# A change to a kernel

A Trainium2 kernel in raw Bass. Each change is traced through the code before it is run; then its result is given, and at the end why.

## The inputs

From the reference program:

~~~python
D_MODEL = 2048
BATCH = 1
SEQ = 256
DEPTH = 1
MEM_LEN = 256
A_HEAD_DIM = 128
A_HEADS = D_MODEL // 256
A_KV_HEADS = A_HEADS // 4
A_GROUP = A_HEADS // A_KV_HEADS
WINDOW = 128
BLOCK = 128
N_BUCKETS = 32
MAX_DISTANCE = 128
B_HEADS = D_MODEL // 512
B_KEY_DIM = 64
B_VAL_DIM = 128
GATE_RANK = 16
GATE_TAU = 16.0
GLA_CHUNK = 16
C_WIDTH = D_MODEL // 4
C_BLOCKS = 4
C_BLOCK_DIM = C_WIDTH // C_BLOCKS
CONV_WIDTH = 4
CONV_LEFT = 2
LRU_C = 8.0
X_HEADS = 4
X_HEAD_DIM = D_MODEL // X_HEADS
D_FF = 4 * D_MODEL
EPS = 1e-6
NEG_INF = -1e30
A_Q = A_HEADS * A_HEAD_DIM
A_KV = A_KV_HEADS * A_HEAD_DIM
B_QK = B_HEADS * B_KEY_DIM
B_V = B_HEADS * B_VAL_DIM
SPLIT_SIZES = (A_Q, A_KV, A_KV, B_QK, B_QK, B_V, B_V, GATE_RANK, GATE_RANK, C_WIDTH, C_WIDTH)
D_IN = sum(SPLIT_SIZES)
D_MIX = A_Q + B_V + C_WIDTH
kernel_name = 'hymba_style_parallel_hybrid_encoder'
~~~

The reference program's inputs, by name, type and shape:

~~~text
x: float32 [1, 256, 2048]
mem: float32 [1, 256, 2048]
rel_bias: float32 [32, 8]
w_in: float32 [1, 2048, 4128]
w_out: float32 [1, 2048, 2048]
attn_sink: float32 [1, 8]
gla_w2_f: float32 [1, 16, 256]
gla_b2_f: float32 [1, 256]
gla_w2_b: float32 [1, 16, 256]
gla_b2_b: float32 [1, 256]
gla_norm: float32 [1, 512]
conv_w: float32 [1, 4, 512]
conv_b: float32 [1, 512]
lru_wa: float32 [1, 2, 4, 128, 128]
lru_ba: float32 [1, 2, 512]
lru_wx: float32 [1, 2, 4, 128, 128]
lru_bx: float32 [1, 2, 512]
lru_lambda: float32 [1, 2, 512]
xq: float32 [1, 2048, 2048]
xk: float32 [1, 2048, 2048]
xv: float32 [1, 2048, 2048]
xo: float32 [1, 2048, 2048]
w_up: float32 [1, 2048, 8192]
w_down: float32 [1, 8192, 2048]
norm_mix_pre: float32 [1, 2048]
norm_mix_post: float32 [1, 2048]
norm_mem: float32 [1, 2048]
norm_x_pre: float32 [1, 2048]
norm_x_post: float32 [1, 2048]
norm_ff_pre: float32 [1, 2048]
norm_ff_post: float32 [1, 2048]
~~~

## The kernel

This version passes the check below. Parts that the changes do not touch are left out, as marked.

~~~python
import math
from contextlib import ExitStack
import numpy as np
import concourse.bass as bass
from concourse import mybir
F32 = mybir.dt.float32
F32R = mybir.dt.float32r
U8 = mybir.dt.uint8
ALU = mybir.AluOpType
ACT = mybir.ActivationFunctionType
AX_X = mybir.AxisListType.X
P = 128
SEQ = 256
MEM = 256
D = 2048
D_IN = 4128
D_FF = 8192
TT = SEQ // P
KC = D // P
NB = 512
UPB = KC // 2
RING = 4
SETS = 4
EPS = 1e-6
A_HEADS, A_KV, A_DIM, WINDOW, N_BUCKETS = 8, 2, 128, 128, 32
B_HEADS, B_KEY, B_VAL, RANK, TAU = 4, 64, 128, 16, 16.0
C_BLKS, TAPS, CONV_LEFT, LRU_C = 4, 4, 2, 8.0
# ... lines 28 to 37 stand in the diff
                  ("gla_b2_f", 2), ("gla_b2_b", 2)):
    ROWS[_name] = (_at, _n)
    _at += _n
# ... lines 41 to 43 left out
def block_chunk(u):
    v = u - UPB * BLK_XO
    if 0 <= v < 2 * UPB:
        early = UPB - 2
        if v < 2 * early:
            return BLK_XO + v // early, v % early
# ... lines 50 to 55 stand in the diff
    ident = np.eye(P, dtype=np.float32)
    rel = np.arange(REL) - (SEQ - 1)
    n = np.abs(rel)
# ... lines 59 to 67 left out
def build_program(nc, t, out):
    ctx = ExitStack()
    with ctx:
        def sb(name, shape, dt=F32):
            return ctx.enter_context(nc.sbuf_tensor(name, shape, dt))
        def sem(name):
            return ctx.enter_context(nc.semaphore(name))
        XAh, XAl = sb("XAh", [P, KC, SEQ], F32R), sb("XAl", [P, KC, SEQ], F32R)
        XBh, XBl = sb("XBh", [P, KC, SEQ], F32R), sb("XBl", [P, KC, SEQ], F32R)
        raw = sb("raw", [P, RING, 2, NB])
        whi, wlo = sb("whi", [P, SETS, 2, NB], F32R), sb("wlo", [P, SETS, 2, NB], F32R)
        stage = sb("stage", [P, 2, TT, NB])
        KTr = sb("KTr", [P, KC * MEM])
        Vr = sb("Vr", [P, TT * D])
        M = sb("M", [P, 11264])
        Abuf = sb("Abuf", [P, 2048])
        ident = sb("ident", [P, P])
# ... lines 85 to 87 left out
        sm = sb("sm", [P, 64])
# ... lines 89 to 98 left out
        x_in = view(KTr, 0, TT, D)
        gate_w = view(KTr, 0, 2, 2 * C_BLKS, P)
        bias = view(KTr, 0, A_HEADS, SEQ + P)
        KT = view(KTr, 0, KC, MEM)
# ... lines 103 to 105 left out
        Vt = view(Vr, 0, TT, D)
# ... lines 107 to 121 left out
        X, Y, gain = view(M, 0, TT, D), view(M, 4096, TT, D), view(M, 8192, D)
# ... lines 123 to 126 left out
        ssq0, sd0, rs0 = sm[:, 0:4], sm[:, 4:8], sm[:, 8:12]
        ssp = sm[:, 12:20].rearrange("p (t n) -> p t n", t=TT)
        vp, sp_, rp = sm[:, 20:22], sm[:, 22:24], sm[:, 24:26]
# ... lines 130 to 134 left out
        def col(name, i):
            return prm[:, ROWS[name][0] + i:ROWS[name][0] + i + 1]
        gp = ctx.enter_context(nc.psum_tensor("gp", [P, 2, TT, NB], F32))
        tp = ctx.enter_context(nc.psum_tensor("tp", [P, 4, NB], F32))
        tpair = tp[:, :, :].rearrange("p (a b) (c n) -> p a (b c) n", a=2, c=2)
        toep = nc.dram_tensor("toep", [P * A_HEADS * REL], F32, kind="Internal").ap()
        raw_landed = [sem(f"raw_landed{i}") for i in range(RING)]
# ... lines 142 to 154 stand in the diff
        wz_hi, wz_lo, z_mm, z_ready, zT_mm, zT_ready = (sem(n) for n in ("wz_hi", "wz_lo", "z_mm", "z_ready", "zT_mm", "zT_ready"))
        ssq_done, var_done, sd_done, rs_done = sem("ssq_done"), sem("var_done"), sem("sd_done"), sem("rs_done")
        blk_T, blk_copied = sem("blk_T"), sem("blk_copied")
        blk_half = sem("blk_half")
        lam_u, lam_e, lam_done = sem("lam_u"), sem("lam_e"), sem("lam_done")
# ... lines 160 to 164 left out
        b_decay, b_prod, b_zero, b_mm, b_AT = (sem(n) for n in ("b_decay", "b_prod", "b_zero", "b_mm", "b_AT"))
        b_sums, b_cross = sem("b_sums"), sem("b_cross")
        b_o, b_sq, b_var, b_sd, b_norm, b_silu, b_T, ob_hi, ob_lo = (sem(n) for n in ("b_o", "b_sq", "b_var", "b_sd", "b_norm", "b_silu", "b_T", "ob_hi", "ob_lo"))
        n_var, n_sd, n_x, n_T, n_hi, n_lo, n_ssq, n_var2, n_sd2 = (sem(n) for n in ("n_var", "n_sd", "n_x", "n_T", "n_hi", "n_lo", "n_ssq", "n_var2", "n_sd2"))
        q_T, q_copied, q_copied2, x_scores, x_max, x_exp, x_prob, x_T, x_PT, x_pv, x_hi, x_lo = (sem(n) for n in (
# ... lines 170 to 175 stand in the diff
            def load_unit(w, row, column, u):
                sp.dma_start(raw[:, u % RING], w[bass.ds(row, 2 * P), bass.ds(column, NB)]
                             .rearrange("(k p) n -> p k n", p=P)).then_inc(raw_landed[u % RING], 16)
            def load_block(w, b, row, column):
                for c in range(UPB):
                    if not (isinstance(b, int) and UPB * b + c < RING):
                        sp.wait_ge(lo_ready, UPB * b + c - RING + 1)
# ... lines 183 to 201 stand in the diff
                load_unit(t["xo"], 2 * P * c, (b - BLK_XO) * NB, u)
            with sp.Fori(2, D // NB) as n:
                load_block(t["xo"], BLK_XO + n, 0, n * NB)
            with sp.Fori(0, QUARTERS) as q:
                for n in range(4):
# ... lines 207 to 217 stand in the diff
                pool.dma_start(Abuf[at:at + n, 0:P], t[name].rearrange("(r c) -> r c", c=P)).then_inc(rows_landed, 16)
            pool.dma_start(wz_raw, t["w_in"][:, COL_Z:COL_Z + 32].rearrange("(k p) n -> p k n", p=P)).then_inc(wz_landed, 16)
            pool.dma_start(onehot, t["onehot"]).then_inc(rel_landed, 16)
# ... lines 221 to 252 left out
            pool.dma_start(X, t["x"].rearrange("(t p) d -> p t d", p=P)).then_inc(x_again, 16)
            pool.dma_start(gain, t["norm_mix_post"].partition_broadcast(P)).then_inc(gain_landed, 16)
            pool.wait_ge(blk_evac, BLK_OUT + 4)
# ... lines 256 to 263 stand in the diff
                if c == 0 and not (isinstance(b, int) and b < 2):
                    pe.wait_ge(blk_evac, b - 1)
                pe.wait_ge(lo_ready, u + 1)
                st = (u if isinstance(u, int) else c) % SETS
                for kk in range(2):
                    kc = 2 * c + kk
                    for tok in range(TT):
                        xh, xl = Xh[:, kc, tok * P:(tok + 1) * P], Xl[:, kc, tok * P:(tok + 1) * P]
                        o = gp[:, par, tok, :]
                        pe.matmul(o, xh, whi[:, st, kk, :], start=(kc == 0), stop=False)
                        pe.matmul(o, xh, wlo[:, st, kk, :], start=False, stop=False)
                        mm = pe.matmul(o, xl, whi[:, st, kk, :], start=False, stop=(kc == KC - 1))
                mm.then_inc(unit_done, 1)
            def transpose_block(src, pair, done, chunks=4):
                for i in range(chunks):
# ... lines 279 to 295 stand in the diff
                for tok in range(TT):
                    for kc in range(KC):
                        wh, wl = (w[:, :, :].rearrange("p a b -> p (a b)")[:, kc * 32:(kc + 1) * 32] for w in (XBh, XBl))
                        xh, xl = XAh[:, kc, tok * P:(tok + 1) * P], XAl[:, kc, tok * P:(tok + 1) * P]
                        pe.matmul(tp[:, tok, 0:32], xh, wh, start=(kc == 0), stop=False)
                        pe.matmul(tp[:, tok, 0:32], xh, wl, start=False, stop=False)
                        mm = pe.matmul(tp[:, tok, 0:32], xl, wh, start=False, stop=(kc == KC - 1))
# ... lines 303 to 373 left out
            def cross_scores(n):
# ... lines 375 to 378 left out
                for tok in range(TT):
                    for f in range(4):
                        mm = pe.matmul(tp[:, 2, tok * MEM:(tok + 1) * MEM], qx[:, f, tok * P:(tok + 1) * P], KT[:, 4 * n + f, :],
                                       start=(f == 0), stop=(f == 3))
                mm.then_inc(x_scores, 1)
            def cross_transpose(n):
                pe.wait_ge(x_prob, 2 * (n + 1))
                for mt in range(2):
                    for tok in range(TT):
                        mm = pe.transpose(tp[:, 3, mt * SEQ + tok * P:mt * SEQ + (tok + 1) * P], Px[:, tok, mt * P:(mt + 1) * P], ident[:, :])
                mm.then_inc(x_T, 1)
            def cross_pv(n):
                pe.wait_ge(x_PT, n + 1)
                for f in range(4):
                    for mt in range(2):
# ... lines 394 to 408 stand in the diff
                    pe.wait_ge(xT_lo, 2 * c + 2)
                elif u == UPB * BLK_K:
                    pe.wait_ge(mT_lo, KC)
                elif u == U_OUT:
                    pe.wait_ge(oa_lo, 2)
                    pe.wait_ge(ob_lo, 4)
# ... lines 415 to 432 stand in the diff
                    z_product()
                if u == 8:
                    pe.wait_ge(rel_landed, 32)
                    pe.matmul(tp[0:A_HEADS, 2, 0:REL], rel_tab[:, :], onehot, start=True, stop=True).then_inc(rel_mm, 1)
# ... lines 437 to 498 left out
                for n in range(X_HEADS):
                    u0 = U_Q + UPB * n
                    if u == u0 + 9:
# ... lines 502 to 505 left out
                        transpose_block(stage[:, n % 2], 0, q_T)
                    if u == u0 + 10:
                        cross_scores(n)
                    if u == u0 + 13:
# ... lines 510 to 525 stand in the diff
                        pe.wait_ge(h_sq, 4 * q + m + 1)
# ... lines 527 to 532 stand in the diff
                act.wait_ge(raw_landed[slot % RING], landed)
                if not (isinstance(u, int) and u < SETS):
                    act.wait_ge(unit_done, u - SETS + 1)
                nc.scalar.copy(whi[:, slot % SETS], raw[:, slot % RING]).then_inc(hi_ready, 1)
            def chunk_hi(pair, Xh, kc0, gname, done):
# ... lines 538 to 552 stand in the diff
                    act.wait_ge(n_ssq, 2 * k + tok)
                nc.scalar.activation(stage[:, :, :, :].rearrange("p a b n -> p (a b n)"), X[:, tok, :], ACT.Square,
                                     accum_out=ssn[:, tok:tok + 1]).then_inc(n_ssq, 1)
            def next_root(k):
                act.wait_ge(n_var2, k + 1)
                nc.scalar.activation(vn, vn, ACT.Sqrt).then_inc(n_sd2, 1)
            def block_square(b, n, k):
                act.wait_ge(unit_done, block_end(b))
# ... lines 561 to 584 stand in the diff
                    nc.scalar.activation(stage[:, :, :, :].rearrange("p a b n -> p (a b n)"), src, ACT.Square,
                                         accum_out=ssq0[:, i:i + 1]).then_inc(ssq_done, 1)
                if u == 9:
                    act.wait_ge(var_done, 1)
                    nc.scalar.activation(sd0, sd0, ACT.Sqrt).then_inc(sd_done, 1)
# ... lines 590 to 690 left out
                for j in range(6):
                    if u == 8 * j + 14:
                        act.wait_ge(blk_T, j + 1)
                        dst = (cx, cy, kT, qT[:, 0:4], qT[:, 4:8], bqk)[j]
                        nc.scalar.copy(dst[:, 0:2, :], tpair[:, 0, 0:2, :]).then_inc(blk_half, 1)
                for j, at in enumerate((88, 91, 94, 102)):
                    if u == at:
                        act.wait_ge(blk_T, 7 + j)
                        nc.scalar.copy(KT[:, 4 * j:4 * j + 2, :], tpair[:, 1, 0:2, :]).then_inc(blk_half, 1)
                for n in range(4):
                    if u == U_OUT + UPB * n + 11:
# ... lines 702 to 714 stand in the diff
                    u0 = U_Q + UPB * n
                    if u == u0 + 13:
                        act.wait_ge(q_T, n + 1)
                        nc.scalar.copy(qx[:, 0:2, :], tpair[:, 0, 0:2, :]).then_inc(q_copied, 1)
                    if u == u0 + 15:
                        act.wait_ge(x_max, n + 1)
                        for tok in range(TT):
                            nc.scalar.activation(Px[:, tok, :], tp[:, 2, tok * MEM:(tok + 1) * MEM], ACT.Exp,
                                                 bias=nm[:, tok:tok + 1], accum_out=den[:, tok:tok + 1]).then_inc(x_exp, 1)
# ... lines 724 to 740 stand in the diff
                            act.wait_ge(blk_evac, BLK_MLP + 8 * q + n + 1)
# ... lines 742 to 753 stand in the diff
                                         accum_out=ssp[:, tok, n:n + 1]).then_inc(y_sq, 1)
            with act.Fori(0, QUARTERS - 1) as q:
                quarter(q, False)
            quarter(QUARTERS - 1, True)
# ... lines 758 to 763 stand in the diff
            def own(ins):
                steps[0] += 1
                ins.then_inc(dve_step, 1)
                dve.wait_ge(dve_step, steps[0])
            def lo(u, slot):
                dve.wait_ge(hi_ready, u + 1)
                nc.vector.tensor_tensor(wlo[:, slot % SETS], raw[:, slot % RING], whi[:, slot % SETS].bitcast(F32), ALU.subtract) \
                    .then_inc(lo_ready, 1)
            def chunk_lo(pair, Xh, Xl, kc0, gname, hi_sem, hi_base, done):
                for i in range(4):
                    if i % 2 == 0:
                        dve.wait_ge(hi_sem, hi_base + i + 2)
                    nc.vector.scalar_tensor_tensor(out=Xl[:, kc0 + i, :], in0=tpair[:, pair, i, :], scalar=col(gname, kc0 + i),
                                                   in1=Xh[:, kc0 + i, :].bitcast(F32), op0=ALU.mult, op1=ALU.subtract).then_inc(done, 1)
            def evac(b, dst, scale, lo_col=0, hi_col=NB, done=True):
                dve.wait_ge(unit_done, block_end(b))
                for tok in range(TT):
                    ins = nc.vector.tensor_scalar(dst[:, tok, :], gp[:, b % 2, tok, lo_col:hi_col], scale[:, tok:tok + 1], None, ALU.mult)
                if done:
                    ins.then_inc(blk_evac, 1)
            def gain_block(b, n, k):
# ... lines 785 to 816 stand in the diff
            def next_rsqrt(k):
                dve.wait_ge(n_sd2, k + 1)
                own(nc.vector.reciprocal(rn, vn))
                if k == 0:
# ... lines 821 to 833 stand in the diff
                if u == 8:
                    dve.wait_ge(prm_T, 2)
                    nc.vector.tensor_copy(prm[:, KC:N_ROWS], tp[:, 0, KC:N_ROWS]).then_inc(prm_ready, 1)
                    dve.wait_ge(prm_ready, 2)
# ... lines 838 to 844 stand in the diff
                    dve.wait_ge(sd_done, 1)
                    own(nc.vector.reciprocal(rs0, sd0))
                    own(nc.vector.tensor_scalar(rbq, rs0[:, 0:2], B_KEY ** -0.5, None, ALU.mult))
# ... lines 848 to 1033 left out
                if u == 99:
                    for i in range(4):
                        if i % 2 == 0:
                            dve.wait_ge(ob_hi, i + 2)
                        nc.vector.scalar_tensor_tensor(out=XAl[:, 8 + i, :], in0=tpair[:, 0, i, :], scalar=col("gla_norm", i),
                                                       in1=XAh[:, 8 + i, :].bitcast(F32), op0=ALU.mult, op1=ALU.subtract).then_inc(ob_lo, 1)
                for j, at in enumerate((88, 91, 94, 102)):
                    if u == UPB * (BLK_K + j) + 11:
                        dve.wait_ge(blk_T, 5 + j)
                        evac(BLK_K + j, stage[:, j % 2], rs0[:, 2:4])
# ... lines 1044 to 1062 stand in the diff
                for n in range(X_HEADS):
                    u0 = U_Q + UPB * n
                    if u == u0 + 11:
# ... lines 1066 to 1081 left out
                    if u == u0 + 18:
                        dve.wait_ge(x_T, n + 1)
                        nc.vector.tensor_copy(PTx, tp[:, 3, :].rearrange("p (m n) -> p m n", m=2)).then_inc(x_PT, 1)
                    if u == u0 + 20:
# ... lines 1086 to 1103 stand in the diff
                        if c == UPB * n + 11:
                            dve.wait_ge(unit_done, UPB * (b + n + 1))
                            for tok in range(TT):
                                ins = nc.vector.tensor_scalar(stage[:, n % 2, tok, :], gp[:, n % 2, tok, :], rn[:, tok:tok + 1], 0.0, ALU.mult, ALU.max)
# ... lines 1108 to 1114 stand in the diff
                            add_down(b + 4 + n, n)
                        if last and c == 4 * UPB + UPB * n + 13:
                            final_gain(n)
            def add_down(b, n):
                dve.wait_ge(unit_done, UPB * (b + 1))
                for tok in range(TT):
                    ins = nc.vector.tensor_tensor(Y[:, tok, NB * n:NB * (n + 1)], gp[:, n % 2, tok, :], Y[:, tok, NB * n:NB * (n + 1)], ALU.add)
                ins.then_inc(blk_evac, 1)
                dve.wait_ge(blk_evac, b + 1)
            def final_gain(n):
                dve.wait_ge(gain_landed, 48)
                for tok in range(TT):
                    dst = Y[:, tok, NB * n:NB * (n + 1)] if n < 3 else stage[:, 1, tok, :]
                    if n < 3:
                        dve.wait_ge(y_sq, 2 * n + tok + 1)
                    ins = nc.vector.tensor_tensor(dst, Y[:, tok, NB * n:NB * (n + 1)], gain[:, NB * n:NB * (n + 1)], ALU.mult)
                own(ins)
# ... lines 1132 to 1146 stand in the diff
def kernel(**inputs):
    import concourse.bacc as bacc
    from concourse.bass_utils import run_bass_kernel_spmd
# ... lines 1150 to 1165 left out
~~~

## The check

Each version is built for the chip and then run in the instruction-level simulator with its race detector on. The run must end, and the outputs must be finite and agree with the reference within bounds. A version can fail by a data race, a semaphore race, a deadlock, NaN or inf, wrong values, a read of memory that it has not written, or a refusal by the build. The simulator fills memory that was never written with NaN and refuses most reads of bytes that still belong to an earlier tile.

## Change 1, to the kernel above

~~~diff
--- before.py
+++ after.py
@@ -28,10 +28,12 @@
 X_HEADS, X_DIM = 4, 512
 COL_AQ, COL_AK, COL_BQ, COL_BV, COL_BG, COL_Z, COL_CX, COL_CY = 0, 1024, 1536, 2048, 2560, 3072, 3104, 3616
 IN_BLOCKS = [COL_CX, COL_CY, COL_AK, COL_AQ, COL_AQ + NB, COL_BQ, COL_BV, COL_BG]
-BLK_K, BLK_V, BLK_OUT, BLK_Q, BLK_XO, BLK_MLP = 8, 12, 16, 20, 24, 28
+BLK_K, BLK_V, BLK_OUT, BLK_V_LAST, BLK_Q, BLK_XO, BLK_MLP = 8, 12, 15, 19, 20, 24, 28
 QUARTERS = 4
 U_OUT, U_Q, U_XO, U_MLP = UPB * BLK_OUT, UPB * BLK_Q, UPB * BLK_XO, UPB * BLK_MLP
 UPQ = 8 * UPB
+HALF = NB // 2
+LEAD = UPB
 ROWS, _at = {}, 0
 for _name, _n in (("norm_mix_pre", 16), ("norm_mem", 16), ("norm_x_pre", 16), ("norm_ff_pre", 16), ("gla_norm", 4),
                   ("conv_w", 16), ("conv_b", 4), ("lru_ba", 8), ("lru_bx", 8), ("lru_lambda", 8),
@@ -50,6 +52,8 @@
         v -= 2 * early
         return BLK_XO + v // 2, early + v % 2
     return u // UPB, u % UPB
+def v_block(n):
+    return BLK_V + n if n < X_HEADS - 1 else BLK_V_LAST
 def block_end(b):
     return UPB * (b + 1) - (2 if isinstance(b, int) and b == BLK_XO else 0)
 def constants():
@@ -142,13 +146,16 @@
         hi_ready, lo_ready, unit_done = sem("hi_ready"), sem("lo_ready"), sem("unit_done")
         blk_evac = sem("blk_evac")
         sq_read = sem("sq_read")
-        x_landed = [sem(f"x_landed{j}") for j in range(4)]
+        x_landed = [sem(f"x_landed{j}") for j in range(UPB)]
         mem_landed, ident_landed, rows_landed, wz_landed = (sem(n) for n in ("mem_landed", "ident_landed", "rows_landed", "wz_landed"))
         row0_landed = sem("row0_landed")
         rel_landed, masks_landed, sink_landed, w2_landed = (sem(n) for n in ("rel_landed", "masks_landed", "sink_landed", "w2_landed"))
         gatew_landed, toep_written, bias_landed = sem("gatew_landed"), sem("toep_written"), sem("bias_landed")
         x_again, gain_landed, out_stored = sem("x_again"), sem("gain_landed"), sem("out_stored")
         tab_set = sem("tab_set")
+        tok1_gained = sem("tok1_gained")
+        y_added, rp_final, y_scaled, y_sum = (sem(n) for n in ("y_added", "rp_final", "y_scaled", "y_sum"))
+        pe_warm = sem("pe_warm")
         prm_T, prm_ready, rel_mm, rel_ready = sem("prm_T"), sem("prm_ready"), sem("rel_mm"), sem("rel_ready")
         xT, xT_hi, xT_lo = sem("xT"), sem("xT_hi"), sem("xT_lo")
         mT, mT_hi, mT_lo = sem("mT"), sem("mT_hi"), sem("mT_lo")
@@ -170,6 +177,12 @@
             "q_T", "q_copied", "q_copied2", "x_scores", "x_max", "x_exp", "x_prob", "x_T", "x_PT", "x_pv", "x_hi", "x_lo"))
         y_zero, h_sq, h_T, h_hi, h_lo, y_sq, y_out = (sem(n) for n in ("y_zero", "h_sq", "h_T", "h_hi", "h_lo", "y_sq", "y_out"))
         dve_step = sem("dve_step")
+        DVE_TILES, POOL_TILES = ((0, 0), (1, 0), (2, 0), (3, 0), (3, 1)), ((0, 1), (1, 1), (2, 1))
+        out_d = out.rearrange("(t p) d -> p t d", p=P)
+        def store(engine, j, tok):
+            engine.dma_start(out_d[:, tok, NB * j:NB * (j + 1)], Y[:, tok, NB * j:NB * (j + 1)]).then_inc(out_stored, 16)
+        def half_bank(h):
+            return tpair[:, h // 2 % 2, 2 * (h % 2):2 * (h % 2) + 2, :]
         block = ctx.enter_context(nc.Block())
         @block.sync
         def _(sp):
@@ -183,19 +196,26 @@
                     load_unit(w, row + 2 * P * c, column, c)
             w_in = t["w_in"]
             x_d = t["x"].rearrange("(t p) d -> p t d", p=P)
-            sp.dma_start(ident[:, :], t["ident"]).then_inc(ident_landed, 16)
-            for j in range(4):
-                sp.dma_start(x_in[:, :, NB * j:NB * (j + 1)], x_d[:, :, NB * j:NB * (j + 1)]).then_inc(x_landed[j], 16)
-                load_unit(w_in, 2 * P * j, IN_BLOCKS[0], j)
+            def load_x(h):
+                sp.dma_start(x_in[:, :, HALF * h:HALF * (h + 1)], x_d[:, :, HALF * h:HALF * (h + 1)]).then_inc(x_landed[h], 16)
+            for u, halves in enumerate(((0,), (1,), (2, 3), (4, 5))):
+                for h in halves:
+                    load_x(h)
+                load_unit(w_in, 2 * P * u, IN_BLOCKS[0], u)
+            for h in (6, 7):
+                load_x(h)
             sp.dma_start(mem_in, t["mem"].rearrange("(t p) d -> p t d", p=P)).then_inc(mem_landed, 16)
             for c in range(RING, UPB):
                 sp.wait_ge(lo_ready, c - RING + 1)
                 load_unit(w_in, 2 * P * c, IN_BLOCKS[0], c)
             for b in range(1, 8):
                 load_block(w_in, b, 0, IN_BLOCKS[b])
-            for b0, w in ((BLK_K, t["xk"]), (BLK_V, t["xv"]), (BLK_OUT, t["w_out"]), (BLK_Q, t["xq"])):
-                with sp.Fori(0, D // NB) as n:
+            for b0, w, blocks in ((BLK_K, t["xk"], 4), (BLK_V, t["xv"], 3), (BLK_OUT, t["w_out"], 4)):
+                with sp.Fori(0, blocks) as n:
                     load_block(w, b0 + n, 0, n * NB)
+            load_block(t["xv"], BLK_V_LAST, 0, 3 * NB)
+            with sp.Fori(0, D // NB) as n:
+                load_block(t["xq"], BLK_Q + n, 0, n * NB)
             for u in range(U_XO, U_XO + 2 * UPB):
                 b, c = block_chunk(u)
                 sp.wait_ge(lo_ready, u - RING + 1)
@@ -207,11 +227,10 @@
                     load_block(t["w_up"], BLK_MLP + 8 * q + n, 0, q * D + n * NB)
                 for n in range(4):
                     load_block(t["w_down"], BLK_MLP + 8 * q + 4 + n, q * D, n * NB)
-            out_d = out.rearrange("(t p) d -> p t d", p=P)
-            for j in range(4):
-                sp.wait_ge(y_out, 2 * (j + 1))
-                sp.dma_start(out_d[:, :, NB * j:NB * (j + 1)], Y[:, :, NB * j:NB * (j + 1)]).then_inc(out_stored, 16)
-            sp.wait_ge(out_stored, 4 * 16)
+            for i, (j, tok) in enumerate(DVE_TILES):
+                sp.wait_ge(y_out, i + 1)
+                store(sp, j, tok)
+            sp.wait_ge(out_stored, (len(DVE_TILES) + len(POOL_TILES)) * 16)
         @block.gpsimd
         def _(pool):
             for name, (at, n) in list(ROWS.items())[1:]:
@@ -256,8 +275,12 @@
             pool.dma_start(gain, t["norm_x_post"].partition_broadcast(P)).then_inc(gain_landed, 16)
             pool.wait_ge(blk_evac, BLK_XO + 4)
             pool.dma_start(gain, t["norm_ff_post"].partition_broadcast(P)).then_inc(gain_landed, 16)
-            pool.wait_ge(n_x, 16)
+            pool.wait_ge(n_x, 32)
             pool.memset(Y, 0.0).then_inc(y_zero, 1)
+            for i, (j, tok) in enumerate(POOL_TILES):
+                pool.wait_ge(y_scaled, i + 1)
+                v = Y[:, tok, NB * j:NB * (j + 1)]
+                nc.gpsimd.tensor_tensor(v, v, X[:, tok, NB * j:NB * (j + 1)], ALU.add).then_inc(y_sum, 1)
         @block.tensor
         def _(pe):
             def unit(b, u, c, par, Xh, Xl):
@@ -279,17 +302,23 @@
                     for tok in range(TT):
                         mm = pe.transpose(tpair[:, pair, i, tok * P:(tok + 1) * P], src[:, tok, i * P:(i + 1) * P], ident[:, :])
                 mm.then_inc(done, 1)
-            def x_chunk(j):
-                pe.wait_ge(x_landed[j], 16)
-                if j >= 2:
-                    pe.wait_ge(xT_lo, 4 * (j - 1))
-                transpose_block(x_in[:, :, NB * j:NB * (j + 1)], j % 2, xT)
+            def transpose_half(src, h, tok, done):
+                for i in range(2):
+                    at = HALF * h + i * P
+                    mm = pe.transpose(half_bank(h)[:, i, tok * P:(tok + 1) * P], src[:, tok, at:at + P], ident[:, :])
+                if done is not None:
+                    mm.then_inc(done, 1)
+            def x_half(h):
+                pe.wait_ge(x_landed[h], 16)
+                if h >= 4:
+                    pe.wait_ge(xT_lo, 2 * (h - 3))
+                for tok in range(TT):
+                    transpose_half(x_in, h, tok, xT if tok == TT - 1 else None)
             pe.wait_ge(ident_landed, 16)
             pe.wait_ge(row0_landed, 16)
             pe.transpose(tp[:, 3, 0:KC], rows[0:KC, :], ident[0:KC, 0:KC]).then_inc(prm_T, 1)
-            x_chunk(0)
-            pe.wait_ge(prm_ready, 1)
-            x_chunk(1)
+            x_half(0)
+            x_half(1)
             def z_product():
                 pe.wait_ge(wz_lo, 1)
                 pe.wait_ge(prm_ready, 2)
@@ -394,15 +423,12 @@
                         mm = pe.matmul(tpair[:, 1, f, :], Vt[:, mt, n * X_DIM + f * P:n * X_DIM + (f + 1) * P], PTx[:, mt, :],
                                        start=(mt == 0), stop=(mt == 1))
                 mm.then_inc(x_pv, 1)
-            def next_chunk(k, j):
-                if j >= 2:
-                    pe.wait_ge(n_lo, KC * k + 4 * (j - 1))
+            def next_half(k, h):
+                if h >= 4:
+                    pe.wait_ge(n_lo, KC * k + 2 * (h - 3))
                 for tok in range(TT):
-                    pe.wait_ge(n_x, 8 * k + 2 * j + tok + 1)
-                    for i in range(4):
-                        mm = pe.transpose(tpair[:, j % 2, i, tok * P:(tok + 1) * P],
-                                          X[:, tok, NB * j + i * P:NB * j + (i + 1) * P], ident[:, :])
-                mm.then_inc(n_T, 1)
+                    pe.wait_ge(n_x, 16 * k + 2 * h + tok + 1)
+                    transpose_half(X, h, tok, n_T if tok == TT - 1 else None)
             for u in range(U_MLP):
                 b, c = block_chunk(u)
                 if b == 0:
@@ -415,18 +441,15 @@
                     pe.wait_ge(oc_lo, 1)
                 elif b in (BLK_XO, BLK_XO + 1) and c % 2 == 0:
                     pe.wait_ge(x_lo, 2 * (c // 2 + 1))
-                if u == U_Q:
-                    next_chunk(0, 0)
-                    next_chunk(0, 1)
                 if b == BLK_Q:
                     pe.wait_ge(n_lo, 2 * c + 2)
-                Xh, Xl = (XBh, XBl) if BLK_K <= b < BLK_OUT or BLK_Q <= b < BLK_XO else (XAh, XAl)
+                Xh, Xl = (XBh, XBl) if BLK_K <= b < BLK_OUT or b == BLK_V_LAST or b >= BLK_XO else (XAh, XAl)
                 unit(b, u, c, b % 2, Xh, Xl)
-                if u in (U_Q, U_Q + 1):
-                    next_chunk(0, 2 + u - U_Q)
-                if u in (0, 1):
-                    x_chunk(2 + u)
-                if u == 4:
+                if U_Q - 6 <= u < U_Q + 2:
+                    next_half(0, u - (U_Q - 6))
+                if u < 6:
+                    x_half(2 + u)
+                if u == 6:
                     pe.wait_ge(rows_landed, 16 * (len(ROWS) - 1))
                     pe.transpose(tp[:, 0, 0:N_ROWS], rows, ident[0:N_ROWS, 0:N_ROWS]).then_inc(prm_T, 1)
                 if u == 7:
@@ -510,16 +533,19 @@
                         cross_transpose(n)
                     if u == u0 + 15:
                         cross_pv(n)
-            for j in range(4):
-                next_chunk(1, j)
-            with pe.Fori(0, QUARTERS) as q:
-                for c0 in range(UPQ):
+            for i in range(16):
+                mm = pe.transpose(tp[:, 3, 0:P], ident[:, :], ident[:, :])
+            mm.then_inc(pe_warm, 1)
+            next_half(1, 0)
+            next_half(1, 1)
+            def quarter(q, first, last):
+                for c0 in range(first, last):
                     n, c = c0 // UPB, c0 % UPB
-                    if n == 0:
+                    if n in (0, 8):
                         pe.wait_ge(n_lo, KC + 2 * c + 2)
                     if n == 4 and c % 2 == 0:
                         pe.wait_ge(h_lo, 4 * q + c // 2 + 1)
-                    Xh, Xl = (XBh, XBl) if n < 4 else (XAh, XAl)
+                    Xh, Xl = (XBh, XBl) if 4 <= n < 8 else (XAh, XAl)
                     unit(BLK_MLP + 8 * q + n, U_MLP + UPQ * q + c0, c, n % 2, Xh, Xl)
                     if c == 1 and 1 <= n <= 4:
                         m = n - 1
@@ -527,6 +553,13 @@
                         if m >= 2:
                             pe.wait_ge(h_lo, 4 * q + m - 1)
                         transpose_block(stage[:, m % 2], m % 2, h_T)
+            for c in range(LEAD):
+                quarter(0, c, c + 1)
+                if c < 6:
+                    next_half(1, 2 + c)
+            with pe.Fori(0, QUARTERS - 1) as q:
+                quarter(q, LEAD, UPQ + LEAD)
+            quarter(QUARTERS - 1, LEAD, UPQ)
         @block.scalar
         def _(act):
             def hi(u, slot, landed):
@@ -538,15 +571,21 @@
                 for i in range(4):
                     g = col(gname, kc0 + i)
                     nc.scalar.activation(Xh[:, kc0 + i, :], tpair[:, pair, i, :], ACT.Copy, scale=g).then_inc(done, 1)
-            def next_hi(k, gname, chunks):
-                for j in chunks:
-                    act.wait_ge(n_T, 4 * k + j + 1)
-                    chunk_hi(j % 2, XBh, 4 * j, gname, n_hi)
+            def half_hi(h, gname, done):
+                for i in range(2):
+                    g = col(gname, 2 * h + i)
+                    nc.scalar.activation(XAh[:, 2 * h + i, :], half_bank(h)[:, i, :], ACT.Copy, scale=g).then_inc(done, 1)
+            def x_hi_half(h):
+                act.wait_ge(xT, h + 1)
+                half_hi(h, "norm_mix_pre", xT_hi)
+            def next_hi(k, gname, h):
+                act.wait_ge(n_T, 8 * k + h + 1)
+                half_hi(h, gname, n_hi)
             def post_root(k):
                 act.wait_ge(n_var, k + 1)
                 nc.scalar.activation(sp_, vp, ACT.Sqrt).then_inc(n_sd, 1)
             def next_square(k, tok):
-                act.wait_ge(n_x, 8 * (k + 1))
+                act.wait_ge(n_x, 16 * (k + 1))
                 if tok == 0:
                     act.wait_ge(sq_read, 8 * (k + 1))
                 if k + tok > 0:
@@ -561,24 +600,31 @@
                 for tok in range(TT):
                     if k + n + tok > 0:
                         act.wait_ge(sq_read, 8 * k + 2 * n + tok)
+                    if tok == 1:
+                        act.wait_ge(tok1_gained, 4 * k + n + 1)
                     nc.scalar.activation(stage[:, 0, tok, :], gp[:, b % 2, tok, :], ACT.Square, accum_out=ssp[:, tok, n:n + 1]) \
                         .then_inc(sq_read, 1)
+            act.dma_start(ident[:, :], t["ident"]).then_inc(ident_landed, 16)
             act.dma_start(rows[0:KC, :], t["norm_mix_pre"].rearrange("(r c) -> r c", c=P)).then_inc(row0_landed, 16)
+            act.wait_ge(ident_landed, 16)
+            nc.scalar.copy(sm[:, 60:61], ident[:, 0:1])
             act.wait_ge(prm_ready, 1)
-            act.wait_ge(xT, 1)
-            chunk_hi(0, XAh, 0, "norm_mix_pre", xT_hi)
             for u in range(U_MLP):
+                if u < 2:
+                    x_hi_half(u)
+                elif 4 <= u < 10:
+                    x_hi_half(u - 2)
                 hi(u, u, 16 * (u // RING + 1))
-                if u in (0, 1, 2):
-                    j = u + 1
-                    act.wait_ge(xT, j + 1)
-                    chunk_hi(j % 2, XAh, 4 * j, "norm_mix_pre", xT_hi)
-                if u == 3:
+                if u == 5:
                     act.wait_ge(wz_landed, 16)
                     nc.scalar.copy(XBh[:, 0:2, :], wz_raw.rearrange("p a b -> p (a b)")).then_inc(wz_hi, 1)
-                if u in (4, 5, 6, 7):
-                    i = u - 4
-                    act.wait_ge(x_landed[3] if i < 2 else mem_landed, 16)
+                if u in (6, 7, 8, 9):
+                    i = u - 6
+                    if i == 0:
+                        for h in range(UPB):
+                            act.wait_ge(x_landed[h], 16)
+                    if i == 2:
+                        act.wait_ge(mem_landed, 16)
                     if i > 0:
                         act.wait_ge(ssq_done, i)
                     src = (x_in if i < 2 else mem_in)[:, i % 2, :]
@@ -702,13 +748,12 @@
                         block_square(BLK_OUT + n, n, 0)
                     if u == U_XO + (UPB * n + 11 if n else 2 * UPB + 1):
                         block_square(BLK_XO + n, n, 1)
-                if u == U_Q + 3:
+                if u == U_Q - 4:
                     post_root(0)
-                    next_hi(0, "norm_x_pre", (0, 1, 2))
-                if u == U_Q + 4:
-                    next_hi(0, "norm_x_pre", (3,))
-                if u in (U_Q + 5, U_Q + 6):
-                    next_square(0, u - U_Q - 5)
+                if U_Q - 1 <= u < U_Q + 7:
+                    next_hi(0, "norm_x_pre", u - (U_Q - 1))
+                if u in (U_Q + 6, U_Q + 7):
+                    next_square(0, u - (U_Q + 6))
                 if u == U_Q + 8:
                     next_root(0)
                 for n in range(X_HEADS):
@@ -724,17 +769,30 @@
                     if u == u0 + 20:
                         act.wait_ge(x_pv, n + 1)
                         for a in range(2):
-                            nc.scalar.copy(XAh[:, 4 * n + 2 * a:4 * n + 2 * a + 2, :], tpair[:, 1, 2 * a:2 * a + 2, :]).then_inc(x_hi, 1)
-            for c in range(4):
-                hi(U_MLP + c, c, 16 * (U_MLP // RING + 1))
+                            nc.scalar.copy(XBh[:, 4 * n + 2 * a:4 * n + 2 * a + 2, :], tpair[:, 1, 2 * a:2 * a + 2, :]).then_inc(x_hi, 1)
+                if u == U_MLP - UPB:
+                    act.wait_ge(sd_done, 1)
+                    act.wait_ge(x_exp, 2 * X_HEADS)
+                    nc.scalar.activation(sm[:, 61:62], sd0[:, 0:1], ACT.Sqrt)
+            def hi_lead(c):
+                hi(U_MLP + c, c, 16 * ((U_MLP + c) // RING + 1))
+            for c in range(3):
+                hi_lead(c)
             block_square(BLK_XO + 3, 3, 1)
+            hi_lead(3)
             post_root(1)
-            next_hi(1, "norm_ff_pre", range(4))
+            next_hi(1, "norm_ff_pre", 0)
+            next_hi(1, "norm_ff_pre", 1)
+            for c in range(4, LEAD):
+                next_hi(1, "norm_ff_pre", c - 2)
+                hi_lead(c)
+            for h in (6, 7):
+                next_hi(1, "norm_ff_pre", h)
             for tok in range(TT):
                 next_square(1, tok)
             next_root(1)
             def quarter(q, last):
-                for c in range(SETS, UPQ if last else UPQ + SETS):
+                for c in range(LEAD, UPQ if last else UPQ + LEAD):
                     hi(U_MLP + UPQ * q + c, c, 16 * (U_MLP // RING + UPQ // RING * q + c // RING + 1))
                     for n in range(4):
                         if c == UPB * n + 11:
@@ -742,12 +800,15 @@
                             nc.scalar.activation(stage[:, n % 2], stage[:, n % 2], ACT.Square).then_inc(h_sq, 1)
                         if c == UPB * n + 14:
                             act.wait_ge(h_T, 4 * q + n + 1)
-                            nc.scalar.copy(XAh[:, 4 * n:4 * n + 4, :], tpair[:, n % 2]).then_inc(h_hi, 1)
+                            nc.scalar.copy(XBh[:, 4 * n:4 * n + 4, :], tpair[:, n % 2]).then_inc(h_hi, 1)
                         if last and n < 3 and c == 4 * UPB + UPB * n + 11:
                             final_square(n)
             def final_square(n):
-                act.wait_ge(blk_evac, BLK_MLP + 8 * 3 + 4 + n + 1)
+                if n < 3:
+                    act.wait_ge(blk_evac, BLK_MLP + 8 * 3 + 4 + n + 1)
                 for tok in range(TT):
+                    if n == 3:
+                        act.wait_ge(y_added, tok + 1)
                     if n + tok > 0:
                         act.wait_ge(y_sq, 2 * n + tok)
                     nc.scalar.activation(stage[:, 0, tok, :], Y[:, tok, NB * n:NB * (n + 1)], ACT.Square,
@@ -758,6 +819,13 @@
             final_square(3)
             act.wait_ge(n_var, 3)
             nc.scalar.activation(sp_, vp, ACT.Sqrt).then_inc(n_sd, 1)
+            act.wait_ge(rp_final, 1)
+            for j, tok in POOL_TILES:
+                v = Y[:, tok, NB * j:NB * (j + 1)]
+                nc.scalar.activation(v, v, ACT.Copy, scale=rp[:, tok:tok + 1]).then_inc(y_scaled, 1)
+            for i, (j, tok) in enumerate(POOL_TILES):
+                act.wait_ge(y_sum, i + 1)
+                store(act, j, tok)
         @block.vector
         def _(dve):
             steps = [0]
@@ -785,32 +853,41 @@
                 dve.wait_ge(gain_landed, 16 * (k + 1))
                 dve.wait_ge(unit_done, block_end(b))
                 if k == 1 and n == 0:
-                    dve.wait_ge(n_x, 8)
-                for tok in range(TT):
-                    dve.wait_ge(sq_read, 8 * k + 2 * n + tok + 1)
+                    dve.wait_ge(n_x, 16)
+                for tok in (1, 0):
+                    if tok == 0:
+                        dve.wait_ge(sq_read, 8 * k + 2 * n + 1)
                     ins = nc.vector.tensor_tensor(Y[:, tok, NB * n:NB * (n + 1)], gp[:, b % 2, tok, :], gain[:, NB * n:NB * (n + 1)], ALU.mult)
+                    if tok == 1:
+                        ins.then_inc(tok1_gained, 1)
                 ins.then_inc(blk_evac, 1)
             def post_norm(k):
                 own(nc.vector.reduce_sum(vp, ssp, AX_X))
                 nc.vector.tensor_scalar(vp, vp, 1.0 / D, EPS, ALU.mult, ALU.add).then_inc(n_var, 1)
                 dve.wait_ge(n_sd, k + 1)
                 own(nc.vector.reciprocal(rp, sp_))
-            def residual(j, dst, done):
+            def residual(h):
+                c0, c1 = HALF * h, HALF * (h + 1)
                 for tok in range(TT):
-                    nc.vector.scalar_tensor_tensor(out=dst[:, tok, NB * j:NB * (j + 1)], in0=Y[:, tok, NB * j:NB * (j + 1)],
-                                                   scalar=rp[:, tok:tok + 1], in1=X[:, tok, NB * j:NB * (j + 1)],
-                                                   op0=ALU.mult, op1=ALU.add).then_inc(done, 1)
+                    nc.vector.scalar_tensor_tensor(out=X[:, tok, c0:c1], in0=Y[:, tok, c0:c1], scalar=rp[:, tok:tok + 1],
+                                                   in1=X[:, tok, c0:c1], op0=ALU.mult, op1=ALU.add).then_inc(n_x, 1)
             def next_residual(k):
                 if k == 0:
                     dve.wait_ge(x_again, 16)
                 dve.wait_ge(blk_evac, (BLK_OUT if k == 0 else BLK_XO) + 4)
+                dve.wait_ge(sq_read, 8 * (k + 1))
                 post_norm(k)
-                residual(0, X, n_x)
-            def next_lo(k, gname, chunks):
-                for j in chunks:
-                    if j < 3:
-                        residual(j + 1, X, n_x)
-                    chunk_lo(j % 2, XBh, XBl, 4 * j, gname, n_hi, KC * k + 4 * j, n_lo)
+                residual(0)
+            def half_lo(h, gname, hi_sem, hi_base, done):
+                dve.wait_ge(hi_sem, hi_base + 2 * h + 2)
+                for i in range(2):
+                    kc = 2 * h + i
+                    nc.vector.scalar_tensor_tensor(out=XAl[:, kc, :], in0=half_bank(h)[:, i, :], scalar=col(gname, kc),
+                                                   in1=XAh[:, kc, :].bitcast(F32), op0=ALU.mult, op1=ALU.subtract).then_inc(done, 1)
+            def x_lo_half(h):
+                half_lo(h, "norm_mix_pre", xT_hi, 0, xT_lo)
+            def next_lo(k, gname, h):
+                half_lo(h, gname, n_hi, KC * k, n_lo)
             def next_var(k):
                 dve.wait_ge(n_ssq, 2 * (k + 1))
                 nc.vector.tensor_scalar(vn, ssn, 1.0 / D, EPS, ALU.mult, ALU.add).then_inc(n_var2, 1)
@@ -821,13 +898,13 @@
                     own(nc.vector.tensor_scalar(rq, rn, X_DIM ** -0.5, None, ALU.mult))
             dve.wait_ge(prm_T, 1)
             nc.vector.tensor_copy(prm[:, 0:KC], tp[:, 3, 0:KC]).then_inc(prm_ready, 1)
-            chunk_lo(0, XAh, XAl, 0, "norm_mix_pre", xT_hi, 0, xT_lo)
             for u in range(U_MLP):
+                if u < 2:
+                    x_lo_half(u)
+                elif 4 <= u < 10:
+                    x_lo_half(u - 2)
                 lo(u, u)
-                if u in (0, 1, 2):
-                    j = u + 1
-                    chunk_lo(j % 2, XAh, XAl, 4 * j, "norm_mix_pre", xT_hi, 4 * j, xT_lo)
-                if u == 3:
+                if u == 5:
                     dve.wait_ge(wz_hi, 1)
                     nc.vector.tensor_tensor(XBl[:, 0:2, :].rearrange("p a b -> p (a b)"), wz_raw.rearrange("p a b -> p (a b)"),
                                             XBh[:, 0:2, :].rearrange("p a b -> p (a b)").bitcast(F32), ALU.subtract).then_inc(wz_lo, 1)
@@ -838,7 +915,7 @@
                 if u == 7:
                     dve.wait_ge(masks_landed, 16)
                     own(nc.vector.tensor_copy(masks[:, :, :], masks_raw))
-                if u == 8:
+                if u == 9:
                     dve.wait_ge(ssq_done, 4)
                     nc.vector.tensor_scalar(sd0, ssq0, 1.0 / D, EPS, ALU.mult, ALU.add).then_inc(var_done, 1)
                 if u == 10:
@@ -1044,19 +1121,21 @@
                     if u == at:
                         dve.wait_ge(blk_half, 7 + j)
                         nc.vector.tensor_copy(KT[:, 4 * j + 2:4 * j + 4, :], tpair[:, 1, 2:4, :]).then_inc(blk_copied, 1)
-                    if u == UPB * (BLK_V + j) + 11:
-                        evac(BLK_V + j, Vt[:, :, NB * j:NB * (j + 1)], rs0[:, 2:4])
+                    if u == UPB * v_block(j) + 11:
+                        evac(v_block(j), Vt[:, :, NB * j:NB * (j + 1)], rs0[:, 2:4])
                 for n in range(4):
                     if u == U_OUT + UPB * n + 11:
                         gain_block(BLK_OUT + n, n, 0)
                     if u == U_XO + (UPB * n + 11 if n else 2 * UPB + 1):
                         gain_block(BLK_XO + n, n, 1)
-                if u == U_Q + 3:
+                if U_Q - 1 <= u < U_Q + 7:
+                    next_lo(0, "norm_x_pre", u - (U_Q - 1))
+                if u == U_Q - 4:
                     next_residual(0)
-                    next_lo(0, "norm_x_pre", (0, 1, 2))
-                if u == U_Q + 4:
-                    next_lo(0, "norm_x_pre", (3,))
-                if u == U_Q + 7:
+                for at, h in ((-3, 1), (-3, 2), (-2, 3), (-2, 4), (-1, 5), (0, 6), (1, 7)):
+                    if u == U_Q + at:
+                        residual(h)
+                if u == U_Q + 8:
                     next_var(0)
                 if u == U_Q + 9:
                     next_rsqrt(0)
@@ -1086,18 +1165,29 @@
                         for a in range(2):
                             dve.wait_ge(x_hi, 2 * n + a + 1)
                             k0 = 4 * n + 2 * a
-                            nc.vector.tensor_tensor(XAl[:, k0:k0 + 2, :], tpair[:, 1, 2 * a:2 * a + 2, :], XAh[:, k0:k0 + 2, :].bitcast(F32),
+                            nc.vector.tensor_tensor(XBl[:, k0:k0 + 2, :], tpair[:, 1, 2 * a:2 * a + 2, :], XBh[:, k0:k0 + 2, :].bitcast(F32),
                                                     ALU.subtract).then_inc(x_lo, 1)
-            for c in range(4):
+            for c in range(3):
                 lo(U_MLP + c, c)
             gain_block(BLK_XO + 3, 3, 1)
             next_residual(1)
-            next_lo(1, "norm_ff_pre", range(4))
+            residual(1)
+            next_lo(1, "norm_ff_pre", 0)
+            residual(2)
+            lo(U_MLP + 3, 3)
+            next_lo(1, "norm_ff_pre", 1)
+            residual(3)
+            for c in range(4, LEAD):
+                next_lo(1, "norm_ff_pre", c - 2)
+                residual(c)
+                lo(U_MLP + c, c)
+            for h in (6, 7):
+                next_lo(1, "norm_ff_pre", h)
             next_var(1)
             next_rsqrt(1)
             dve.wait_ge(y_zero, 1)
             def quarter(q, last):
-                for c in range(SETS, UPQ if last else UPQ + SETS):
+                for c in range(LEAD, UPQ if last else UPQ + LEAD):
                     lo(U_MLP + UPQ * q + c, c)
                     b = BLK_MLP + 8 * q
                     for n in range(4):
@@ -1108,7 +1198,7 @@
                             ins.then_inc(blk_evac, 1)
                         if c == UPB * n + 14:
                             dve.wait_ge(h_hi, 4 * q + n + 1)
-                            nc.vector.tensor_tensor(XAl[:, 4 * n:4 * n + 4, :], tpair[:, n % 2], XAh[:, 4 * n:4 * n + 4, :].bitcast(F32),
+                            nc.vector.tensor_tensor(XBl[:, 4 * n:4 * n + 4, :], tpair[:, n % 2], XBh[:, 4 * n:4 * n + 4, :].bitcast(F32),
                                                     ALU.subtract).then_inc(h_lo, 1)
                             dve.wait_ge(h_lo, 4 * q + n + 1)
                         if c == 4 * UPB + UPB * n + 11:
@@ -1132,15 +1222,25 @@
             with dve.Fori(0, QUARTERS - 1) as q:
                 quarter(q, False)
             quarter(QUARTERS - 1, True)
-            add_down(BLK_MLP + 31, 3)
-            final_gain(3)
+            last_block = slice(3 * NB, 4 * NB)
+            dve.wait_ge(unit_done, UPB * (BLK_MLP + 32))
+            for tok in range(TT):
+                v = Y[:, tok, last_block]
+                nc.vector.tensor_tensor(v, gp[:, 1, tok, :], v, ALU.add).then_inc(y_added, 1)
+            for tok in range(TT):
+                dve.wait_ge(y_added, tok + 1)
+                ins = nc.vector.tensor_tensor(stage[:, 1, tok, :], Y[:, tok, last_block], gain[:, last_block], ALU.mult)
+            own(ins)
             dve.wait_ge(y_sq, 8)
-            post_norm(2)
-            for j in range(4):
-                for tok in range(TT):
-                    v = Y[:, tok, NB * j:NB * (j + 1)]
-                    nc.vector.scalar_tensor_tensor(out=v, in0=v if j < 3 else stage[:, 1, tok, :], scalar=rp[:, tok:tok + 1],
-                                                   in1=X[:, tok, NB * j:NB * (j + 1)], op0=ALU.mult, op1=ALU.add).then_inc(y_out, 1)
+            own(nc.vector.reduce_sum(vp, ssp, AX_X))
+            nc.vector.tensor_scalar(vp, vp, 1.0 / D, EPS, ALU.mult, ALU.add).then_inc(n_var, 1)
+            dve.wait_ge(n_sd, 3)
+            nc.vector.reciprocal(rp, sp_).then_inc(rp_final, 1)
+            dve.wait_ge(rp_final, 1)
+            for j, tok in DVE_TILES:
+                v = Y[:, tok, NB * j:NB * (j + 1)]
+                nc.vector.scalar_tensor_tensor(out=v, in0=v if j < 3 else stage[:, 1, tok, :], scalar=rp[:, tok:tok + 1],
+                                               in1=X[:, tok, NB * j:NB * (j + 1)], op0=ALU.mult, op1=ALU.add).then_inc(y_out, 1)
 _INS = ["x", "mem", "rel_bias", "w_in", "w_out", "attn_sink", "gla_w2_f", "gla_b2_f", "gla_w2_b", "gla_b2_b", "gla_norm", "conv_w",
         "conv_b", "lru_wa", "lru_ba", "lru_wx", "lru_bx", "lru_lambda", "xq", "xk", "xv", "xo", "w_up", "w_down", "norm_mix_pre",
         "norm_mix_post", "norm_mem", "norm_x_pre", "norm_x_post", "norm_ff_pre", "norm_ff_post"]
~~~

### Trace

1. Inventory, in diff order.
- Constants: `BLK_OUT` is 15, `BLK_V_LAST` is 19, `HALF` 256, `LEAD` 8; `U_OUT` is 120, `U_Q` 160, `U_XO` 192, `U_MLP` 224.
- Semaphores: eight `x_landed`, plus `tok1_gained`, `y_added`, `rp_final`, `y_scaled`, `y_sum`, `pe_warm`.
- SP: x arrives in halves, V is 3+1 blocks, five stores remain.
- Pool: `n_x` 32, three final additions.
- PE: half transposes, XA/XB swapped from cross-attention on, warm-up transposes, MLP lead of 8 units.
- ACT: ident DMA, half copies, `sm` columns 60 and 61, `tok1_gained` wait, scaling and stores.
- DVE: `gain_block` takes tok 1 first, residual halves, `y_added`, final tail.

2. Which banks do the halves use? `half_bank(h)` picks pair h//2%2 and two 256-column pieces, so half h is in tp bank h%4. Half 4 waits `xT_lo` 2, half 7 waits 8: exactly half h-4 consumed. The prm transpose in bank 3 is read before `prm_ready` 1; ACT waits for that before any `xT_hi`, and unit 0 needs `xT_lo` 2, so half 3 is ordered. The prm transpose after unit 6 reuses bank 0; unit 6 needs `xT_lo` 14, covering half 4. That reuse is ordered.

3. Does the start deadlock? Unit 2 needs half 2, which PE transposes after unit 0. ACT copies it at u=4 before `hi(4)`, and nothing earlier needs unit 2. At u=8 DVE has finished half 6 before it waits `prm_T` 2, which needs unit 6. Half 7 is at u=9; `hi(9)` needs unit_done 6. Then ssq reaches 4 on ACT before its `var_done` wait, and DVE sets `var_done` at u=9. The start advances. Pool's waits before reusing KTr are left out.

4. Reordered blocks. Evacuations: 14 at 123, 15 at 131, 18 at 155, 19 at 163, 20 at 171. The count stays ascending; block 20 waits for 19 and block 21 for 20. Pool's `BLK_OUT + 4` is 19, after block 18's gain. `v_block(3)` gives 19, written to Vt at 163, before cross PV. XB keeps mem for block 19, whereas XA is overwritten from u=159, after PE has passed all output units. The early `oa_lo`, `ob_lo`, `oc_lo` producers are mostly unseen; the printed `ob_lo` is at u=99, before 120.

5. Norm before Q. PE half 0 after unit 154 waits `n_x` 2. DVE produces it at u=156, whose hi waits unit_done 153. Half 3 after unit 157 waits 8, given at u=158 (unit_done 155). Half 4 waits `n_lo` 2 at u=159, half 7 waits `n_lo` 8 at u=162, with hi needing 159. Unit 160 needs `n_lo` 2. At the end half 7 is copied at 166 and unit 167 needs 16. No cycle appears.

6. Now `gain_block` against `block_square`. The old DVE waited for both squares before its last read and `blk_evac`. Now ACT squares tok 0, then waits `tok1_gained` and squares tok 1. DVE gains tok 1, waits only `sq_read >= 8*k + 2*n + 1`, gains tok 0 and increments `blk_evac`. So `blk_evac` no longer says that ACT has finished reading `gp[:, b % 2, 1, :]`. Between ACT and DVE no bank collides, since each tok is one bank. Does anything else hold PE back?

7. Ordinary case, block 16: its square is at ACT u=139. Block 18 starts at unit 144 and needs `lo_ready` 145, hence `hi(144)`, issued on ACT after the square. ScalarE's queue is strict FIFO, so this route closes blocks 15 to 18. Block 25 squares at 211 and block 27 starts at 216: closed likewise. Block 27's square precedes the later hi that block 29 needs.

8. Block 24 differs. `block_chunk` gives v=0..5 to block 24, 6..11 to 25, 12 and 13 to 24, 14 and 15 to 25. Block 26, same parity 0, starts at unit 208. Its square and gain stand at `U_XO + 2*UPB + 1` = 209, after `hi(209)`. Unit 208 needs `lo_ready` 209, whose hi is `hi(208)`: before the square on ACT. Its other wait is `blk_evac` 25, given by DVE's tok 0 gain. That gain depends on `sq_read` 9, the tok 0 square only. The tok 1 square gives 10, which no one has waited for.

9. Followed out: unit 208 writes `gp[:, 0, 0, :]` with three matmuls, then `gp[:, 0, 1, :]`, the bank ACT's tok 1 Square reads. PE has no wait reaching that Square: xo blocks 26 and 27 have no `x_lo` wait, and `lo_ready` 209 predates it. In usual timing ACT finishes during DVE's tok 0 operation, but that is timing and not an edge. The Trainium skill's PSUM page asks for a semaphore guard per bank and quadrant, and says that two engines on one bank raise a collision. So this pair is unordered.

10. Cross and MLP. x_hi/x_lo write XB after block 19 is past; XO reads XB; up blocks read XA, down blocks XB. The warm transposes use bank 3 after unit 222 has waited `x_lo` 8. ACT's `hi_lead(4)` needs unit_done 225, so unit 224 and `n_lo` 18, supplied by half 0 before it. Half 2 follows unit 224 and meets `next_hi` at c=4. In the Fori, n runs 1 to 8 with n=8 on par 0 and `n_lo` already full. This holds.

11. Tail. `y_sq` 8 precedes `rp_final`; ACT scales three Y tiles, Pool adds X in SBUF (legal), ACT stores after `y_sum`. DVE tiles are disjoint; eight stores give 128. Y's memset waits `n_x` 32, all residual reads. `sm` columns 60 and 61 may be named in left-out lines; nothing printed touches them.

12. Weighing: one printed pair lacks an edge, ACT's tok 1 Square of block 24 against PE's first tok 1 matmul of block 26. It exists on every schedule as a missing order, though the actual overlap is unlikely; a detector that follows semaphore order should report it. No printed deadlock comes earlier. The forecast is a data race in PSUM, with some doubt as to how the detector judges order.

Verdict before the run: it fails with a data race (chance of passing: 30 in 100).

### Result

The version failed with a data race.

~~~text
PsumBankConflict: PSUM bank conflict (core 0): PE WRITE(gp) and the earlier Activation READ(gp) both use PSUM bank 1, partitions 0-31, and nothing orders them: the earlier instruction is Activation instruction #405 and engine PE is only synchronized with Activation instructions through #404.
Prior Instruction I-7938 : ACT Activation wait:S[tok1_gained]>=5 out=[dt.float32@stage_set+512:[[2048, 128], [1, 512]], dt.float32@sm_set+16:[[64, 128], [1, 1]]] in=[dt.float32@gp_set+512:[[2048, 128], [1, 512]], 0, 1, 0] func=ActivationFunctionType.Square  update:S[sq_read]++1
Current Instruction I-4757 :  PE Matmult out=[dt.float32@gp_set+512:[[2048, 128], [1, 512]]] in=[dt.float32r@whi_set:[[4096, 128], [1, 512]], dt.float32r@XBh_set+128:[[4096, 128], [1, 128]]] start_tensor_calc=True stop_tensor_calc=False tile_size=(128, 128) tile_position=(0, 0) 
~~~

## Trying a fix

Steps 8 and 9 found this. The message's Activation READ waits `tok1_gained` >= 5, so it is block 24's tok 1 Square, which raises `sq_read` to 10; the PE WRITE to `gp_set+512`, PSUM bank 1, is block 26's first tok 1 matmul. PE needs that count before unit 208.

~~~diff
--- before.py
+++ after.py
@@ -442,4 +442,6 @@
                 elif b in (BLK_XO, BLK_XO + 1) and c % 2 == 0:
                     pe.wait_ge(x_lo, 2 * (c // 2 + 1))
+                elif b == BLK_XO + 2 and c == 0:
+                    pe.wait_ge(sq_read, 10)
                 if b == BLK_Q:
                     pe.wait_ge(n_lo, 2 * c + 2)
~~~

PE now waits for both Squares of block 24. ACT reaches them after `hi(209)`, which needs `unit_done` 206, and DVE's tok 1 gain needs nothing from unit 208, so no cycle forms. Increment 11 follows ACT's own wait for 10, so the count is safe. The other gained blocks stay ordered by a later `hi`. The lead units, the shifted MLP loop and the tail have not yet been reached in the run and may hide a second fault. Chance of passing: 77 in 100.

The patched version passed the check.

The run confirms that the wait for `sq_read` 10 supplies the missing edge and that no other fault follows in the check; the patched version was not run on a chip. It cures the fault and keeps the tok 1 gain first. It gives up only PE's freedom to start unit 208 before block 24's tok 1 Square is done. The other gained blocks still rest on a later `hi`, without a wait of their own.

## Why change 1 failed

The rule that decides is that accesses by two engines to one PSUM bank and the same quadrant of 32 partitions need an order. The Trainium skill's PSUM page states it, and says that the chip neither stalls nor arbitrates: an overlap raises an error and can spoil the Square's data.

Before the change, DVE waited for both squares before its last gain, so `blk_evac` covered every reader of the two banks.

The trace in hindsight. The forecast was right. Steps 8 and 9 decided it, and the message bears them out.

Step 10 is false in one place: "after unit 222 has waited `x_lo` 8". The test covers only `BLK_XO` and `BLK_XO + 1`; value 8 belongs to c=6, which is units 204 and 206. Bank 3 is still free by then, so its conclusion stands.

Steps 3, 4 and 11 left Pool waits, some output producers or `sm` names to unprinted lines. The patched version, which keeps the rest of the change, settles those doubts for the check. Step 12's "the actual overlap is unlikely" was a guess.

To carry over. When a change reorders the readers of a PSUM bank, check that the waits in front of the bank's next writer, taken together, still follow every reader. Test the block with an irregular schedule separately, since a later ACT instruction may order the ordinary blocks by accident.
